# A change to a kernel

A Trainium2 kernel in Tile for eight cores. Each change is traced through the code before it is run; then its result is given, and at the end why.

## The inputs

From the reference program:

~~~python
D_MODEL = 2048
BATCH = 1
SEQ = 512
DEPTH = 1
HEAD_DIM = 64
N_HEADS_A = 16
N_HEADS_B = 16
N_KV_B = 2
REP_B = N_HEADS_B // N_KV_B
D_A = N_HEADS_A * HEAD_DIM
D_B = N_HEADS_B * HEAD_DIM
D_KV_B = N_KV_B * HEAD_DIM
D_MIX = D_A + D_B
IN_COLS = 3 * D_A + D_B + 2 * D_KV_B
N_ALIBI = N_HEADS_A + N_HEADS_B
DILATED_CFG = ((128, 1), (512, 4), (2048, 16))
SWA_WINDOW = 128
BLK = 128
D_FF = -(-(8 * D_MODEL) // (3 * 256)) * 256
EPS = 1e-6
kernel_name = "hybrid_dilated_swa_sink_alibi"
_drawn_inputs = setup_float32
def setup_float32(seed: int = 0) -> dict:
    key = jax.random.key(0)
    ks = jax.random.split(key, 12)
    f32 = jnp.float32
    x = jax.random.normal(ks[0], (BATCH, SEQ, D_MODEL), f32)
    attn_norm = 1.0 + 0.05 * jax.random.normal(ks[1], (DEPTH, D_MODEL), f32)
    w_in = jax.random.normal(ks[2], (DEPTH, D_MODEL, IN_COLS), f32) * D_MODEL ** -0.5
    sinks = 0.5 * jax.random.normal(ks[3], (DEPTH, N_HEADS_B), f32)
    out_norm_a = 1.0 + 0.05 * jax.random.normal(ks[4], (DEPTH, D_A), f32)
    out_norm_b = 1.0 + 0.05 * jax.random.normal(ks[5], (DEPTH, D_B), f32)
    w_out = jax.random.normal(ks[6], (DEPTH, D_MIX, D_MODEL), f32) * D_MIX ** -0.5
    ffn_norm = 1.0 + 0.05 * jax.random.normal(ks[7], (DEPTH, D_MODEL), f32)
    w_gate = jax.random.normal(ks[8], (DEPTH, D_MODEL, D_FF), f32) * D_MODEL ** -0.5
    w_up = jax.random.normal(ks[9], (DEPTH, D_MODEL, D_FF), f32) * D_MODEL ** -0.5
    w_down = jax.random.normal(ks[10], (DEPTH, D_FF, D_MODEL), f32) * D_FF ** -0.5
    final_norm = 1.0 + 0.05 * jax.random.normal(ks[11], (D_MODEL,), f32)
    return {"x": x, "attn_norm": attn_norm, "w_in": w_in, "sinks": sinks,
            "out_norm_a": out_norm_a, "out_norm_b": out_norm_b, "w_out": w_out,
            "ffn_norm": ffn_norm, "w_gate": w_gate, "w_up": w_up, "w_down": w_down,
            "final_norm": final_norm}
def setup_float32(seed=0):
    import zlib
    import numpy as np
    out = dict(_drawn_inputs(seed))
    spreads = {}
    factors = {}
    for name, (base, spread) in spreads.items():
        noise = np.random.default_rng([zlib.crc32(name.encode()), seed]).standard_normal(out[name].shape)
        drawn = base * np.exp(spread * noise) if base else spread * noise
        out[name] = __import__('jax').numpy.asarray(drawn.astype(out[name].dtype))
    for name, factor in factors.items():
        out[name] = (out[name] * factor).astype(out[name].dtype)
    return out
def setup_inputs():
    return {k: jnp.asarray(v).astype(jnp.bfloat16) for k, v in setup_float32(0).items()}
~~~

## The kernel

This version passes the check below.

~~~python
import contextlib
import numpy as np
from concourse import mybir
import concourse.bass as bass
from concourse.masks import make_identity
ALL = ("core_a", "core_b", "hbm")
BF = mybir.dt.bfloat16
F32 = mybir.dt.float32
F32R = mybir.dt.float32r
ACT = mybir.ActivationFunctionType
ALU = mybir.AluOpType
AX = mybir.AxisListType
ET = mybir.EngineType
EPS = 1e-6
NEG = -1e30
D = 2048
def input_shard_spec():
    return {
        "sinks": (None, ALL),
        "out_norm_a": (None, ALL),
        "out_norm_b": (None, ALL),
        "w_out": (None, None, ALL),
        "ffn_norm": (None, ALL),
        "w_gate": (None, None, ALL),
        "w_up": (None, None, ALL),
        "w_down": (None, None, ALL),
        "final_norm": (ALL,),
    }
def tables():
    p = np.arange(128)[:, None]
    j = np.arange(512)[None, :]
    dist = 384 + p - j
    mult = ((dist <= 128).astype(np.float64) + (dist % 4 == 0) + (dist % 16 == 0)) * (dist >= 0)
    lnm = np.where(mult > 0, np.log(np.maximum(mult, 1e-9)), NEG).astype(np.float32)
    idx = np.arange(32, dtype=np.float64)
    s = np.exp2(-8.0 * (idx + 1.0) / 32)
    sa, sb = s[0::2], s[1::2]
    sl = np.stack([[-sa[2 * c], -sa[2 * c + 1], -sb[2 * c], -sb[2 * c + 1]] for c in range(8)])
    return lnm, np.broadcast_to(sl[:, None, :], (8, 128, 4)).astype(np.float32).copy()
def weave(dense, light):
    n, m = len(dense), len(light)
    i = 0
    for j, f in enumerate(light):
        f()
        upto = (j + 1) * n // m
        while i < upto:
            dense[i]()
            i += 1
    while i < n:
        dense[i]()
        i += 1
def kernel(tc, ins, outs):
    nc = tc.nc
    G = [list(range(8))]
    x = ins["x"][0]
    w_in = ins["w_in"][0]
    out = outs[0][0]
    lnm_np, sl_np = tables()
    lnm_d = nc.inline_tensor(lnm_np, name="lnm")
    sl_d = nc.inline_tensor(sl_np, name="slopes")
    def after(later, earlier):
        tc.add_manual_dep(later.ins, earlier.ins.name,
                          mybir.DependencyInfo(mybir.DependencyClass.Sync, mybir.DependencyReason.DATA), reason="order")
    with contextlib.ExitStack() as st:
        st.enter_context(tc.manual_schedule(engines={ET.PE, ET.DVE, ET.Activation, ET.Pool, ET.SP}))
        pool = st.enter_context(tc.sbuf_pool(name="sb", bufs=1))
        rot = st.enter_context(tc.sbuf_pool(name="rot", bufs=3))
        attn_cm = tc.sbuf_pool(name="attn", bufs=1, side="right")
        attn = attn_cm.__enter__()
        psum = st.enter_context(tc.psum_pool(name="ps", bufs=1))
        upl = st.enter_context(tc.sbuf_pool(name="upl", bufs=2))
        early_cm = tc.sbuf_pool(name="early", bufs=1)
        early = early_cm.__enter__()
        nbufs = {"mm": 3, "S": 2, "PT": 2, "po": 1}
        def bank(tag, shape, dt=F32):
            return psum.tile(shape, dt, tag=tag, name=tag, bufs=nbufs[tag])
        GX = pool.tile([128, 4, 8, 260], BF, name="GX")
        G2 = pool.tile([128, 4, 8, 258], BF, name="G2")
        AC = pool.tile([128, 2, 5, 8, 256], BF, name="AC")
        AR = pool.tile([128, 2, 4, 256], BF, name="AR")
        wd = pool.tile([128, 6, 8, 256], BF, name="wd")
        wdf = wd[:].rearrange("p j r f -> p (j r f)")
        acf = AC[:].rearrange("p h j r f -> p (h j r f)")
        xT = wdf[:, 0:8192].rearrange("p (k s) -> p k s", k=16)
        xs = [wdf[:, 8192:10240], wdf[:, 10240:12288], acf[:, 0:2048], acf[:, 2048:4096]]
        wkv = acf[:, 4096:8192].rearrange("p (k c) -> p k c", k=16)
        g2f = G2[:].rearrange("p t r f -> p (t r f)")
        gxf = GX[:].rearrange("p i r f -> p (i r f)")
        cc = st.enter_context(
            tc.collective(replica_groups=G, shared_outs=[t[:] for t in (GX, G2, AC, AR)], sems=26)
        )
        sems = list(cc.sems)
        def bcast(dst, src, pattern, sizes=None):
            sem = sems.pop(0)
            inc = cc.remote_dma_broadcast_einops(dst.bitcast(F32), src.bitcast(F32), remote_sem=sem, repeat=pattern,
                                                 sizes=sizes)
            trig = cc.last_trigger
            cc.wait_inc(sem, inc, acquire=[dst])
            return trig
        xv = x.rearrange("(t p) d -> p t d", p=128)
        wA = [g2f[:, 4128 + 2048 * i:4128 + 2048 * i + 2048].rearrange("p (k c) -> p k c", k=16) for i in range(2)]
        wA.append(acf[:, 16896:18944].rearrange("p (k c) -> p k c", k=16))
        wA.append(acf[:, 10240:12288].rearrange("p (k c) -> p k c", k=16))
        wv = w_in.rearrange("(k p) c -> p k c", p=128)
        gains = early.tile([16, 128], BF, name="gains")
        gain2 = early.tile([4, 128], BF, name="gain2")
        aux = AR[:].rearrange("p h b f -> p (h b f)").bitcast(F32)
        lnm, dist = aux[:, 0:512], aux[:, 512:1024]
        slc = pool.tile([128, 4], F32, name="slc")
        snk = pool.tile([128, 2], BF, name="snk")
        def ld_x(t):
            nc.sync.dma_start(out=xs[t], in_=xv[:, t, :])
        def ld_wa(kc):
            for i in range(3):
                nc.sync.dma_start(out=wA[i][:, 4 * kc:4 * kc + 4, :],
                                  in_=wv[:, 4 * kc:4 * kc + 4, bass.ds(pid * 128 + 1024 * i, 128)])
        nc.scalar.dma_start(out=gains[0:16, :], in_=ins["attn_norm"][0].rearrange("(k p) -> k p", p=128))
        nc.scalar.dma_start(out=gain2[0:1, :], in_=ins["out_norm_a"][:, :])
        nc.scalar.dma_start(out=gain2[1:2, :], in_=ins["out_norm_b"][:, :])
        nc.scalar.dma_start(out=gain2[2:4, :], in_=ins["ffn_norm"][0].rearrange("(k p) -> k p", p=128))
        ld_x(0)
        ld_x(1)
        pid = nc.sync.partition_id()
        ld_wa(0)
        ld_x(2)
        ld_x(3)
        ld_wa(1)
        nc.sync.dma_start(out=slc[:], in_=sl_d[bass.ds(pid, 1), :, :].rearrange("o p f -> (o p) f"))
        nc.sync.dma_start(out=snk[:], in_=ins["sinks"][:, :].to_broadcast([128, 2]))
        ld_wa(2)
        ld_wa(3)
        nc.sync.dma_start(out=lnm[:, 256:512], in_=lnm_d[:, 256:512])
        for kc in range(2):
            nc.sync.dma_start(out=wkv[:, 8 * kc:8 * kc + 8, :], in_=wv[:, 8 * kc:8 * kc + 8, 4096:4352])
        for kc in range(2):
            nc.sync.dma_start(out=wA[3][:, 8 * kc:8 * kc + 8, :],
                              in_=wv[:, 8 * kc:8 * kc + 8, bass.ds(pid * 128 + 3072, 128)])
        nc.sync.dma_start(out=lnm[:, 0:256], in_=lnm_d[:, 0:256])
        wo = pool.tile([128, 16, 256], BF, name="wo")
        xo = pool.tile([128, 4, 256], BF, name="xo")
        gf = pool.tile([128, 256], BF, name="gf")
        def ld_wo(q, gate=None):
            d = nc.sync.dma_start(out=wo[:, 8 * q:8 * q + 8, :],
                                  in_=ins["w_out"][0].rearrange("(k p) c -> p k c", p=128)[:, 8 * q:8 * q + 8, :])
            if gate is not None:
                after(d, gate)
        ld_wo(0)
        wgu = {}
        def ld_up(n, b, gate, p=pool, qs=(0, 1)):
            lo = min(256 * b, 448)
            if (n, b) not in wgu:
                wgu[n, b] = p.tile([128, 16, 256], BF, name=f"{n}{b}", bufs=1)
            for q in qs:
                d = nc.sync.dma_start(out=wgu[n, b][:, 8 * q:8 * q + 8, :],
                                      in_=ins[n][0].rearrange("(k p) c -> p k c", p=128)[:, 8 * q:8 * q + 8, lo:lo + 256])
                after(d, gate)
        warm = pool.tile([128, 512], BF, name="warm")
        nc.vector.memset(warm[:], 0.5)
        idb = pool.tile([128, 128], BF, name="idb")
        make_identity(nc, idb[:])
        idf = pool.tile([128, 128], F32, name="idf")
        make_identity(nc, idf[:])
        onf = pool.tile([128, 128], F32, name="onf")
        nc.vector.memset(onf[:], 1.0)
        onr = pool.tile([128, 128], F32R, name="onr")
        nc.vector.tensor_copy(out=onr[:], in_=onf[:])
        onb = pool.tile([128, 1], BF, name="onb")
        nc.vector.memset(onb[:], 1.0)
        mhalf = pool.tile([128, 4], F32, name="mhalf")
        nc.vector.memset(mhalf[:], -0.5)
        gc = pool.tile([128, 4], F32, name="gc")
        gcb = pool.tile([128, 16], BF, name="gcb")
        gcf = pool.tile([128, 16], F32, name="gcf")
        mhs = pool.tile([128, 1], F32, name="mhs")
        epst = pool.tile([128, 1], F32, name="epst")
        nc.vector.memset(epst[:], EPS)
        def rstd_from(dst, src, n):
            w = int(np.prod(dst.shape[1:]))
            nc.gpsimd.tensor_scalar(out=dst, in0=src, scalar1=1.0 / n, scalar2=EPS, op0=ALU.mult, op1=ALU.add)
            nc.gpsimd.tensor_tensor(out=dst, in0=dst, in1=mhalf[:, 0:w], op=ALU.pow)
        def diag(rstd, n):
            dg = rot.tile([128, n, 128], F32R, name="dg", bufs=2)
            for t in range(n):
                nc.vector.tensor_scalar(out=dg[:, t, :], in0=idf[:], scalar1=rstd[:, t:t + 1], scalar2=None,
                                        op0=ALU.mult)
            return dg
        def bc_diag(dst, dg, n):
            ps = bank("S", [128, 128 * n])
            for t in range(n):
                nc.tensor.matmul(ps[:, t * 128:(t + 1) * 128], onr[:], dg[:, t, :], start=True, stop=True)
            nc.scalar.copy(out=dst, in_=ps[:])
        def bc_rows(dst, rstd, n):
            bc_diag(dst, diag(rstd, n), n)
        nc.gpsimd.iota(dist, pattern=[[-1, 512]], base=384, channel_multiplier=1,
                       allow_small_or_imprecise_dtypes=True)
        mA = [attn.tile([128, 512], F32, name=f"mA{h}") for h in range(2)]
        mB = [attn.tile([128, 256], F32, name=f"mB{h}") for h in range(2)]
        nsk = pool.tile([128, 2], F32, name="nsk")
        LB0 = [attn.tile([128, 129], F32, name=f"LBz{h}") for h in range(2)]
        LB = [[attn.tile([128, 257], F32, name=f"LB{h}{i}") for i in range(2)] for h in range(2)]
        def biases():
            nc.vector.tensor_scalar(out=nsk[:], in0=snk[:], scalar1=-1.0, scalar2=None, op0=ALU.mult)
            for h in range(2):
                nc.vector.tensor_copy(out=LB0[h][:, 128:129], in_=nsk[:, h:h + 1])
                for i in range(2):
                    nc.vector.tensor_copy(out=LB[h][i][:, 256:257], in_=nsk[:, h:h + 1])
                nc.vector.tensor_scalar(out=mB[h][:], in0=dist[:, 256:512], scalar1=slc[:, 2 + h:3 + h], scalar2=None,
                                        op0=ALU.mult)
                nc.gpsimd.affine_select(out=mB[h][:], in_=mB[h][:], compare_op=ALU.is_ge, fill=NEG, base=128,
                                        pattern=[[-1, 256]], channel_multiplier=1)
                nc.gpsimd.affine_select(out=mB[h][:], in_=mB[h][:], compare_op=ALU.is_ge, fill=NEG, base=-1,
                                        pattern=[[1, 256]], channel_multiplier=-1)
        def bias_a(c):
            cs = slice(256 * c, 256 * c + 256)
            for h in range(2):
                nc.vector.scalar_tensor_tensor(out=mA[h][:, cs], in0=dist[:, cs], scalar=slc[:, h:h + 1],
                                               in1=lnm[:, cs], op0=ALU.mult, op1=ALU.add)
        ssq = pool.tile([128, 4, 4], F32, name="ssq")
        rstd1 = pool.tile([128, 4], F32, name="rstd1")
        r1bc = attn.tile([128, 512], F32, name="r1bc")
        qT, kT, vA = [attn.tile([128, 512], BF, name=n) for n in ("qTa", "kTa", "vA")]
        qTb, kTb = [attn.tile([128, 512], BF, name=n) for n in ("qTb", "kTb")]
        vB = attn.tile([128, 256], BF, name="vB")
        acc = {}
        def x_tr(t, kh, act=False, tag="PT"):
            def f():
                tp = bank(tag, [128, 8, 128], BF)
                for k in range(8):
                    nc.tensor.transpose(tp[:, k, :], xs[t][:, (8 * kh + k) * 128:(8 * kh + k + 1) * 128], idb[:])
                if act:
                    for k in range(8):
                        nc.scalar.mul(xT[:, 8 * kh + k, t * 128:(t + 1) * 128], tp[:, k, :],
                                      gcf[:, 8 * kh + k:8 * kh + k + 1])
                    return
                nc.vector.tensor_tensor(out=xT[:, 8 * kh:8 * kh + 8, t * 128:(t + 1) * 128], in0=tp[:],
                                        in1=gcb[:, 8 * kh:8 * kh + 8].unsqueeze(2).to_broadcast([128, 8, 128]),
                                        op=ALU.mult)
            return f
        def x_sq(t, q, n):
            w = D // n
            junk = acf[:, 14848:16896]
            nc.scalar.activation(out=junk[:, 0:w], in_=xs[t][:, q * w:(q + 1) * w], func=ACT.Square,
                                 accum_out=ssq[:, t, q:q + 1])
        def x_rstd(hf, n):
            ts = slice(2 * hf, 2 * hf + 2)
            if n == 1:
                rstd_from(rstd1[:, ts], ssq[:, ts, 0], D)
            else:
                nc.vector.reduce_sum(out=rstd1[:, ts], in_=ssq[:, ts, 0:n], axis=AX.X)
                rstd_from(rstd1[:, ts], rstd1[:, ts], D)
        def qk_a(kc, hf, part=None):
            k0, k1 = {None: (0, 4), 0: (0, 2), 1: (2, 4)}[part]
            def f():
                if kc == 0 and k0 == 0:
                    acc["qk", hf] = bank("mm", [128, 2, 256])
                qk = acc["qk", hf]
                for k in range(4 * kc + k0, 4 * kc + k1):
                    r = xT[:, k, 256 * hf:256 * hf + 256]
                    nc.tensor.matmul(qk[:, 0, :], wA[0][:, k, :], r, start=k == 0, stop=k == 15, skip_group_check=True)
                    nc.tensor.matmul(qk[:, 1, :], wA[1][:, k, :], r, start=False, stop=k == 15, skip_group_check=True)
            return f
        def ev_qk(hf):
            qk = acc["qk", hf]
            hs = slice(256 * hf, 256 * hf + 256)
            nc.vector.scalar_tensor_tensor(out=qT[:, hs], in0=qk[:, 0, :], scalar=0.125, in1=r1bc[:, hs],
                                           op0=ALU.mult, op1=ALU.mult)
            nc.vector.tensor_tensor(out=kT[:, hs], in0=qk[:, 1, :], in1=r1bc[:, hs], op=ALU.mult)
        def v_a(kc, hf, part=None):
            k0, k1 = {None: (0, 4), 0: (0, 2), 1: (2, 4)}[part]
            def f():
                if kc == 0 and k0 == 0:
                    acc["v", hf] = bank("mm", [128, 2, 128])
                v = acc["v", hf]
                for k in range(4 * kc + k0, 4 * kc + k1):
                    for t in range(2):
                        nc.tensor.matmul(v[:, t, :], xT[:, k, 256 * hf + t * 128:256 * hf + (t + 1) * 128],
                                         wA[2][:, k, :], start=(k == 0 and t == 0), stop=k == 15,
                                         skip_group_check=True)
            return f
        def ev_v(hf):
            for t in range(2):
                nc.scalar.mul(vA[:, 256 * hf + t * 128:256 * hf + (t + 1) * 128], acc["v", hf][:, t, :],
                              rstd1[:, 2 * hf + t:2 * hf + t + 1])
        wg = acf[:, 12288:14336].rearrange("p (k i c) -> p k i c", k=16, i=2)
        xg = acf[:, 8192:10240].rearrange("p (k c) -> p k c", k=16)
        KVR = acf[:, 18944:20480].rearrange("p (r f) -> p r f", r=8)
        rg = pool.tile([128, 1], F32, name="rg")
        kk = early.tile([128, 2, 64], BF, name="kk")
        kvs = early.tile([128, 192], BF, name="kvs")
        def kv_prep(kc):
            ks = slice(8 * kc, 8 * kc + 8)
            for i in range(2):
                nc.gpsimd.tensor_copy(out=wg[:, ks, i, :], in_=wkv[:, ks, bass.ds(grp * 64 + 128 * i, 64)])
        def kv_x():
            nc.gpsimd.tensor_copy(out=xg, in_=xT[:, :, bass.ds(tok * 128, 128)])
        def kv_mm(k0):
            def f():
                if k0 == 0:
                    acc["kv"] = bank("mm", [128, 128])
                for k in range(k0, k0 + 8):
                    nc.tensor.matmul(acc["kv"][:], xg[:, k, :], wg[:, k, :, :].rearrange("p a b -> p (a b)"),
                                     start=k == 0, stop=k == 15)
            return f
        def kv_ev():
            p = acc["kv"]
            nc.vector.tensor_scalar(out=kk[:], in0=p[:, 0:64].unsqueeze(1).to_broadcast([128, 2, 64]),
                                    scalar1=rg[:], scalar2=None, op0=ALU.mult)
            nc.scalar.mul(kvs[:, 128:192], p[:, 64:128], rg[:])
        def kv_send():
            tp = bank("PT", [128, 128], BF)
            nc.tensor.transpose(tp[:], kk[:].rearrange("p a b -> p (a b)"), idb[:])
            nc.vector.tensor_copy(out=kvs[:, 0:128], in_=tp[:])
            bcast(KVR, kvs[:], "R p f -> S p R f")
        def kv_recv():
            nc.gpsimd.tensor_copy(out=kTb[:].rearrange("p (t f) -> p t f", t=4), in_=KVR[:, bass.ds(grp * 4, 4), 0:128])
            nc.gpsimd.tensor_copy(out=vB[:].rearrange("p (t f) -> p t f", t=4), in_=KVR[:, bass.ds(grp * 4, 4), 128:192])
        def q_b(c, hf):
            def f():
                hs = slice(256 * hf, 256 * hf + 256)
                if c == 0:
                    acc["qb"] = bank("mm", [128, 256])
                for k in range(4 * c, 4 * c + 4):
                    nc.tensor.matmul(acc["qb"][:], wA[3][:, k, :], xT[:, k, hs], start=k == 0, stop=k == 15)
                if c == 3:
                    nc.vector.scalar_tensor_tensor(out=qTb[:, hs], in0=acc["qb"][:], scalar=0.125, in1=r1bc[:, hs],
                                                   op0=ALU.mult, op1=ALU.mult)
            return f
        trig = {}
        def attention(is_a, hf):
            q, k, v = (qT, kT, vA) if is_a else (qTb, kTb, vB)
            go, gcol = (0, 0) if is_a else (2, 1)
            st8 = {}
            def s1(t):
                def f():
                    k0 = 0 if is_a else max(0, t - 1)
                    nb = t + 1 - k0
                    nk = nb * 128
                    nm = rot.tile([128, 2], F32, name="nm", bufs=4)
                    ss = rot.tile([128, 2], F32, name="ss", bufs=4)
                    sps, Ls, Ps = [], [], []
                    for h in range(2):
                        hp = slice(64 * h, 64 * h + 64)
                        sp = bank("S", [128, 512])
                        nc.tensor.matmul(sp[:, 0:nk], q[hp, t * 128:(t + 1) * 128], k[hp, k0 * 128:k0 * 128 + nk],
                                         start=True, stop=True)
                        sps.append(sp)
                    for h in range(2):
                        if is_a:
                            L = attn.tile([128, 512], F32, name="L", bufs=3)
                            bias, init, ne = mA[h][:, 512 - nk:512], 3e38, nk
                        else:
                            L = LB0[h] if t == 0 else LB[h][t % 2]
                            bias, init, ne = mB[h][:, 256 - nk:256], nsk[:, h:h + 1], nk + 1
                        nc.vector.tensor_tensor_reduce(out=L[:, 0:nk], in0=sps[h][:, 0:nk], in1=bias, scale=-1.0,
                                                       scalar=init, op0=ALU.add, op1=ALU.min,
                                                       accum_out=nm[:, h:h + 1])
                        P = attn.tile([128, 513], BF, name="P", bufs=4)
                        nc.scalar.activation(out=P[:, 0:ne], in_=L[:, 0:ne], func=ACT.Exp, bias=nm[:, h:h + 1],
                                             scale=-1.0, accum_out=ss[:, h:h + 1])
                        Ps.append(P)
                    st8[t] = (k0, nb, nk, Ps, ss)
                return f
            def s1b(t):
                def f():
                    k0, nb, nk, Ps, ss = st8[t]
                    nc.vector.reciprocal(out=ss[:], in_=ss[:])
                    Pns = []
                    for h in range(2):
                        Pn = attn.tile([128, 512], BF, name="Pn", bufs=4)
                        nc.vector.tensor_scalar(out=Pn[:, 0:nk], in0=Ps[h][:, 0:nk], scalar1=ss[:, h:h + 1],
                                                scalar2=None, op0=ALU.mult)
                        Pns.append(Pn)
                    st8[t] = (k0, nb, nk, Pns)
                return f
            def s2(t):
                def f():
                    k0, nb, nk, Ps = st8[t]
                    pt = bank("PT", [128, 2, nk], BF)
                    for h in range(2):
                        for b in range(nb):
                            nc.tensor.transpose(pt[:, h, b * 128:(b + 1) * 128], Ps[h][:, b * 128:(b + 1) * 128], idb[:])
                    pts = attn.tile([128, 2, 512], BF, name="pts", bufs=2)
                    (nc.scalar.copy if t == 3 and is_a else nc.vector.tensor_copy)(out=pts[:, :, 0:nk], in_=pt[:])
                    st8[t] = (k0, nb, pts)
                return f
            def s3(t):
                def f():
                    k0, nb, pts = st8[t]
                    if t % 2 == 0:
                        st8["sq"] = attn.tile([128, 256], BF, name="sq", bufs=2)
                        st8["sd"] = attn.tile([128, 2, 130], BF, name="sd", bufs=4)
                    sq, sd = st8["sq"], st8["sd"]
                    po = bank("po", [128, 128])
                    for h in range(2):
                        hp = slice(64 * h, 64 * h + 64)
                        for b in range(nb):
                            kb = k0 + b
                            vv = (v[:, kb * 128 + 64 * h:kb * 128 + 64 * h + 64] if is_a
                                  else v[:, kb * 64:kb * 64 + 64])
                            nc.tensor.matmul(po[hp, :], vv, pts[:, h, b * 128:(b + 1) * 128], start=b == 0,
                                             stop=b == nb - 1)
                    i = t % 2
                    nc.scalar.activation(out=sq[:, 128 * i:128 * i + 128], in_=po[:], func=ACT.Square)
                    nc.scalar.mul(sd[:, i, 0:128], po[:], gc[:, gcol:gcol + 1])
                return f
            def s4():
                sq, sd = st8["sq"], st8["sd"]
                pq = bank("po", [128, 2])
                for i in range(2):
                    nc.tensor.matmul(pq[:, i:i + 1], sq[:, 128 * i:128 * i + 128], onb[:], start=True, stop=True)
                trig[is_a, hf] = nc.scalar.copy(out=sd[:, :, 128:130].bitcast(F32).rearrange("p t o -> p (t o)"),
                                                in_=pq[:])
                gw = GX[:, go + hf, :, :]
                bcast(gw, sd[:].rearrange("p t f -> p (t f)"), "R p f -> S p R f")
            return {"s1": s1, "s1b": s1b, "s2": s2, "s3": s3, "s4": s4}
        x1 = pool.tile([128, 4, 256], F32, name="x1")
        rab = pool.tile([128, 2, 4], F32, name="rab")
        def w_out(hf):
            st8 = {}
            def part(t, i):
                def f():
                    if i == 1:
                        st8[1, t] = bank("mm", [128, 256])
                    elif t % 2 == 0:
                        st8[0] = bank("mm", [128, 2, 256])
                    dst = st8[1, t][:] if i == 1 else st8[0][:, t % 2, :]
                    for r in range(8):
                        o = 130 * (t % 2)
                        nc.tensor.matmul(dst, GX[:, 2 * i + hf, r, o:o + 128], wo[:, 8 * i + r, :], start=r == 0,
                                         stop=r == 7)
                return f
            def stats(i):
                def f():
                    for t in (2 * hf, 2 * hf + 1):
                        o = 130 * (t % 2) + 128
                        nc.vector.reduce_sum(out=rab[:, i, t:t + 1],
                                             in_=GX[:, 2 * i + hf, :, o:o + 2].bitcast(F32).rearrange("p r o -> p (r o)"), axis=AX.X)
                    ts = slice(2 * hf, 2 * hf + 2)
                    rstd_from(rab[:, i, ts], rab[:, i, ts], 1024)
                return f
            def fin_a(t):
                def f():
                    nc.vector.scalar_tensor_tensor(out=x1[:, t, :], in0=st8[0][:, t % 2, :], scalar=rab[:, 0, t:t + 1],
                                                   in1=xo[:, t, :], op0=ALU.mult, op1=ALU.add)
                return f
            def finx(t):
                def f():
                    x1b = rot.tile([128, 256], BF, name="x1b", bufs=2)
                    nc.vector.scalar_tensor_tensor(out=x1b[:], in0=st8[1, t][:], scalar=rab[:, 1, t:t + 1],
                                                   in1=x1[:, t, :], op0=ALU.mult, op1=ALU.add)
                    st8["x", t] = x1b
                return f
            def fint(t):
                def f():
                    x1b = st8["x", t]
                    s2 = rot.tile([128, 258], BF, name="s2", bufs=4)
                    junk = rot.tile([128, 256], BF, name="junk", bufs=2)
                    nc.scalar.activation(out=junk[:, 0:256], in_=x1b[:], func=ACT.Square,
                                         accum_out=s2[:, 256:258].bitcast(F32))
                    tp = bank("S" if t == 1 else "PT", [128, 256], BF)
                    for c in range(2):
                        nc.tensor.transpose(tp[:, c * 128:(c + 1) * 128], x1b[:, c * 128:(c + 1) * 128], idb[:])
                    for c in range(2):
                        if hf == 0:
                            g = nc.scalar.mul(s2[:, c * 128:(c + 1) * 128], tp[:, c * 128:(c + 1) * 128], gc[:, 2 + c:3 + c])
                        else:
                            g = nc.vector.tensor_scalar(out=s2[:, c * 128:(c + 1) * 128], in0=tp[:, c * 128:(c + 1) * 128],
                                                    scalar1=gc[:, 2 + c:3 + c], scalar2=None, op0=ALU.mult)
                    trig["x1", t] = g
                    bcast(G2[:, t, :, :], s2[:], "R p f -> S p R f")
                return f
            def finr(t):
                nc.vector.scalar_tensor_tensor(out=x1[:, t, :], in0=st8[1, t][:], scalar=rab[:, 1, t:t + 1],
                                               in1=x1[:, t, :], op0=ALU.mult, op1=ALU.add)
            a, b = 2 * hf, 2 * hf + 1
            return {"A": [part(a, 0), part(b, 0)], "SA": stats(0), "FA": [fin_a(a), fin_a(b)], "SB": stats(1),
                    "B": [part(a, 1), part(b, 1)], "X": [finx(a), finx(b)], "T": [fint(a), fint(b)],
                    "R": lambda: (finr(a), finr(b))}
        rstd2 = pool.tile([128, 4], F32, name="rstd2")
        r2bc = pool.tile([128, 2, 256], F32, name="r2bc")
        def up_stats(hf):
            for t in (2 * hf, 2 * hf + 1):
                nc.vector.reduce_sum(out=rstd2[:, t:t + 1],
                                     in_=G2[:, t, :, 256:258].bitcast(F32).rearrange("p r o -> p (r o)"), axis=AX.X)
            ts = slice(2 * hf, 2 * hf + 2)
            rstd_from(rstd2[:, ts], rstd2[:, ts], D)
            box = []
            return (lambda: box.append(diag(rstd2[:, ts], 2))), (lambda: bc_diag(r2bc[:, hf, :], box[0], 2))
        def up(j, hf):
            st8 = {}
            def rhs(k):
                return G2[:, 2 * hf:2 * hf + 2, k // 2, (k % 2) * 128:(k % 2) * 128 + 128]
            def mm(i, k0):
                def f():
                    if i == 0 and k0 == 0:
                        st8["p"] = bank("mm", [128, 2, 256] if j < 5 else [128, 1, 256])
                    lo = 64 if j == 4 else (j % 2) * 128
                    w = wgu["wr"] if j == 5 else wgu[("w_gate", "w_up")[i], j // 2]
                    for k in range(k0, k0 + 8):
                        lw = w[:, k, :] if j == 5 else w[:, k, lo:lo + 128]
                        nc.tensor.matmul(st8["p"][:, i, :].rearrange("p (t f) -> p t f", t=2), lw, rhs(k),
                                         start=k == 0, stop=k == 15)
                return f
            def mt(i, t):
                def f():
                    if t == 0 and i == 0:
                        st8["p"] = bank("mm", [128, 2, 256])
                    for k in range(16):
                        nc.tensor.matmul(st8["p"][:, i, t * 128:t * 128 + 128], wgu[("w_gate", "w_up")[i], 0][:, k, 0:128],
                                         G2[:, t, k // 2, (k % 2) * 128:(k % 2) * 128 + 128], start=k == 0,
                                         stop=k == 15)
                return f
            def fin():
                p = st8["p"]
                n = 128 if j < 5 else 64
                sl = upl.tile([128, 256], BF, name="sl")
                ac = upl.tile([128, 256], BF, name="ac", bufs=3)
                if j < 5:
                    gs = upl.tile([128, 2, 256], F32, name="gs")
                    nc.vector.tensor_tensor(out=gs[:], in0=p[:],
                                            in1=r2bc[:, hf:hf + 1, :].to_broadcast([128, 2, 256]), op=ALU.mult)
                    g, u = gs[:, 0, :], gs[:, 1, :]
                else:
                    gs = upl.tile([128, 2, 256], F32, name="gs")
                    nc.vector.tensor_tensor(out=gs[0:64, 0, :], in0=p[0:64, 0, :], in1=r2bc[0:64, hf, :], op=ALU.mult)
                    nc.vector.tensor_tensor(out=gs[0:64, 1, :], in0=p[64:128, 0, :], in1=r2bc[64:128, hf, :],
                                            op=ALU.mult)
                    g, u = gs[0:64, 0, :], gs[0:64, 1, :]
                nc.scalar.activation(out=sl[0:n], in_=g, func=ACT.Silu)
                nc.vector.tensor_tensor(out=ac[0:n], in0=sl[0:n], in1=u, op=ALU.mult)
                if j < 5:
                    bcast(AC[:, hf, j, :, :], ac[:], "R p f -> S p R f")
                else:
                    bcast(AR[:, hf, :, :], ac[0:64], "R (a b) f -> S (R a) b f", {"a": 16, "b": 4})
            ps = [mm(0, 0), mm(0, 8)] + ([mm(1, 0), mm(1, 8)] if j < 5 else [])
            if (j, hf) == (0, 0):
                ps = [mt(0, 0), mt(1, 0), mt(0, 1), mt(1, 1)]
            return ps + [fin]
        rf = pool.tile([128, 4], F32, name="rf")
        def down(t, hs=(0,)):
            ts = slice((t % 2) * 128, (t % 2) * 128 + 128)
            for h in hs:
                c0, w = ((0, 192), (192, 64))[h] if t == 3 else (0, 256)
                cs = slice(c0, c0 + w)
                pd = bank("mm", [128, w])
                for j in range(5):
                    for r in range(8):
                        nc.tensor.matmul(pd[:], AC[:, t // 2, j, r, ts], wd[:, j, r, cs], start=(j == 0 and r == 0),
                                         stop=False)
                for b in range(4):
                    nc.tensor.matmul(pd[:], AR[:, t // 2, b, ts], wd[:, 5, b, cs], start=False, stop=b == 3)
                x2 = lp.tile([128, w], F32, name=f"x2{w}")
                s3 = lp.tile([128, w + 2], BF, name=f"s3{w}")
                ds, ss = (slice(2, w + 2), slice(0, 2)) if w == 192 else (slice(0, w), slice(w, w + 2))
                nc.vector.tensor_tensor(out=x2[:], in0=pd[:], in1=x1[:, t, cs], op=ALU.add)
                junk = rot.tile([128, 256], BF, name="junk", bufs=2)
                trig["sq", t] = nc.scalar.activation(out=junk[:, 0:w], in_=x2[:], func=ACT.Square,
                                                     accum_out=s3[:, ss].bitcast(F32))
                nc.vector.tensor_tensor(out=s3[:, ds], in0=x2[:], in1=gf[:, cs], op=ALU.mult)
                xr = gxf[:, 2064 * t:2064 * t + (2080 if t == 3 else 2064)].rearrange("p (r f) -> p r f", r=8)
                dst = xr if t < 3 else xr[:, :, 0:194] if h == 0 else xr[:, :, 194:260]
                bcast(dst, s3[:], "R p f -> S p R f")
        def finish(t):
            r = rf[:, t:t + 1]
            if t < 3:
                xr = gxf[:, 2064 * t:2064 * t + 2064].rearrange("p (r f) -> p r f", r=8)
                nc.vector.reduce_sum(out=r, in_=xr[:, :, 256:258].bitcast(F32).rearrange("p r o -> p (r o)"), axis=AX.X)
            else:
                xr = gxf[:, 6192:8272].rearrange("p (r f) -> p r f", r=8)
                xf = gxf[:, 6192:8272].bitcast(F32).rearrange("p (r f) -> p r f", r=8)
                nc.vector.reduce_sum(out=r, in_=xf[:, :, 0:130:129], axis=AX.XY)
            nc.scalar.activation(out=r, in_=r, func=ACT.Sqrt, scale=1.0 / D, bias=epst[:])
            nc.vector.reciprocal(out=r, in_=r)
        def finish_out(t):
            r = rf[:, t:t + 1]
            w = 258 if t < 3 else 260
            xr = gxf[:, 2064 * t:2064 * t + 8 * w].rearrange("p (r f) -> p r f", r=8)
            d = 0 if t < 3 else 2
            n = 1 if t < 3 else 4
            for g in range(n):
                ot = lp.tile([128, 8 // n, 256], BF, name=f"ot{n}", bufs=max(2, n))
                nc.vector.tensor_scalar(out=ot[:], in0=xr[:, 8 // n * g:8 // n * g + 8 // n, d:d + 256], scalar1=r,
                                        scalar2=None, op0=ALU.mult)
                last = nc.sync.dma_start(out=out[t * 128:(t + 1) * 128, 2048 // n * g:2048 // n * g + 2048 // n],
                                         in_=ot[:].rearrange("p r c -> p (r c)"))
            return last
        def dummy(n):
            def f():
                ps = bank("po", [128, 512])
                for _ in range(n):
                    nc.tensor.matmul(ps[:], warm[:, 0:128], warm[:], start=True, stop=True)
            return f
        ppid = nc.gpsimd.partition_id()
        grp = ppid // 4
        tok = ppid % 4
        dummy(6)()
        gps = bank("S", [128, 16], BF)
        nc.tensor.transpose(gps[:], gains[:], idb[0:16, 0:16])
        nc.vector.tensor_copy(out=gcb[:], in_=gps[:])
        nc.vector.tensor_copy(out=gcf[:], in_=gps[:])
        x_tr(0, 0)()
        x_tr(0, 1, True, "S")()
        x_tr(1, 0)()
        x_tr(1, 1, False, "S")()
        x_sq(0, 0, 1)
        x_sq(1, 0, 1)
        qk_a(0, 0)()
        v_a(0, 0)()
        x_rstd(0, 1)
        x_tr(2, 0)()
        x_tr(2, 1, False, "S")()
        x_tr(3, 0, True)()
        x_tr(3, 1, False, "S")()
        x_sq(2, 0, 1)
        gps2 = bank("po", [128, 4], BF)
        nc.tensor.transpose(gps2[:], gain2[:], idb[0:4, 0:4])
        nc.vector.tensor_copy(out=gc[:], in_=gps2[:])
        kv_x()
        dg0 = diag(rstd1[:, 0:2], 2)
        biases()
        qk_a(1, 0)()
        v_a(1, 0)()
        qk_a(0, 1)()
        bc_diag(r1bc[:, 0:256], dg0, 2)
        x_sq(3, 0, 1)
        x_rstd(1, 1)
        qk_a(2, 0)()
        v_a(2, 0)()
        nc.gpsimd.tensor_copy(out=rg[:], in_=rstd1[:, bass.ds(tok, 1)])
        kv_prep(0)
        kv_prep(1)
        qk_a(3, 0)()
        ev_qk(0)
        bias_a(1)
        v_a(3, 0)()
        ev_v(0)
        A = [attention(True, h) for h in range(2)]
        B = [attention(False, h) for h in range(2)]
        w0, w1 = w_out(0), w_out(1)
        def S(X, n, t):
            X[t // 2][n](t)()
        qk_a(1, 1)()
        S(A, "s1", 0)
        qk_a(2, 1, 0)()
        S(A, "s1", 1)
        qk_a(2, 1, 1)()
        S(A, "s1b", 0)
        qk_a(3, 1, 0)()
        S(A, "s2", 0)
        S(A, "s1b", 1)
        kv_mm(0)()
        S(A, "s3", 0)
        S(A, "s2", 1)
        kv_mm(8)()
        kv_ev()
        S(A, "s3", 1)
        qk_a(3, 1, 1)()
        kv_send()
        dg1 = diag(rstd1[:, 2:4], 2)
        q_b(0, 0)()
        A[0]["s4"]()
        ld_wo(1, trig[True, 0])
        nc.sync.dma_start(out=xo[:], in_=xv[:, :, bass.ds(pid * 256, 256)])
        ld_up("w_gate", 0, trig[True, 0])
        q_b(1, 0)()
        bc_diag(r1bc[:, 256:512], dg1, 2)
        bias_a(0)
        q_b(2, 0)()
        q_b(3, 0)()
        kv_recv()
        v_a(0, 1)()
        S(B, "s1", 0)
        v_a(1, 1)()
        S(B, "s1", 1)
        S(B, "s1b", 0)
        v_a(2, 1)()
        v_a(3, 1)()
        S(B, "s2", 0)
        S(B, "s1b", 1)
        q_b(0, 1)()
        S(B, "s3", 0)
        ev_v(1)
        S(B, "s2", 1)
        ev_qk(1)
        q_b(1, 1)()
        S(B, "s3", 1)
        q_b(2, 1)()
        B[0]["s4"]()
        ld_up("w_up", 0, trig[False, 0])
        nc.sync.dma_start(out=gf[:], in_=ins["final_norm"][:].rearrange("(o c) -> o c", o=1).to_broadcast([128, 256]))
        S(A, "s1", 2)
        w0["SA"]()
        w0["A"][0]()
        S(A, "s1", 3)
        w0["A"][1]()
        w0["B"][0]()
        w0["SB"]()
        w0["FA"][0]()
        w0["FA"][1]()
        S(A, "s1b", 2)
        w0["B"][1]()
        w0["X"][0]()
        w0["X"][1]()
        w0["T"][0]()
        q_b(3, 1)()
        w0["T"][1]()
        ld_up("w_gate", 1, trig["x1", 1])
        S(A, "s1b", 3)
        S(A, "s2", 2)
        S(A, "s2", 3)
        S(A, "s3", 2)
        S(B, "s1", 2)
        U = {(j, h): up(j, h) for h in range(2) for j in range(6)}
        u = U[0, 0]
        u[0]()
        S(A, "s3", 3)
        S(B, "s1", 3)
        w0["R"]()
        S(B, "s1b", 2)
        u[1]()
        A[1]["s4"]()
        ld_up("w_up", 1, trig[True, 1])
        us = up_stats(0)
        u[2]()
        S(B, "s2", 2)
        S(B, "s1b", 3)
        u[3]()
        us[0]()
        S(B, "s3", 2)
        S(B, "s2", 3)
        us[1]()
        w1["SA"]()
        w1["A"][0]()
        S(B, "s3", 3)
        nc.scalar.activation(out=mhs[:], in_=onf[:, 0:1], func=ACT.Silu)
        w1["A"][1]()
        B[1]["s4"]()
        u[4]()
        w1["FA"][0]()
        w1["FA"][1]()
        u = U[1, 0]
        u[0]()
        u[1]()
        early_cm.__exit__(None, None, None)
        attn_cm.__exit__(None, None, None)
        lp = st.enter_context(tc.sbuf_pool(name="lp", bufs=2, side="right", reuse_waits="tile"))
        wgu["wr"] = wr = lp.tile([128, 16, 128], BF, name="wr", bufs=1)
        ld_up("w_gate", 2, trig[False, 1], lp)
        ld_up("w_up", 2, trig[False, 1], lp)
        u[2]()
        w1["SB"]()
        u[3]()
        u[4]()
        w1["B"][0]()
        w1["B"][1]()
        w1["X"][0]()
        w1["X"][1]()
        u = U[2, 0]
        u[0]()
        w1["T"][0]()
        w1["T"][1]()
        w1["R"]()
        for f in u[1:]:
            f()
        nc.gpsimd.tensor_copy(out=wr[:, :, 0:64], in_=wgu["w_gate", 2][:, :, 192:256])
        nc.gpsimd.tensor_copy(out=wr[:, :, 64:128], in_=wgu["w_up", 2][:, :, 192:256])
        wdv = ins["w_down"][0].rearrange("(r f) c -> r f c", r=8)
        for r in range(8):
            d = nc.sync.dma_start(out=wd[:, 0:5, r, :], in_=wdv[r, 0:640, :].rearrange("(j p) c -> p j c", p=128))
            after(d, trig["x1", 3])
        for r in range(8):
            d = nc.sync.dma_start(out=wd[16 * r:16 * r + 16, 5, 0:4, :],
                                  in_=wdv[r, 640:704, :].rearrange("(a b) c -> a b c", b=4))
        for j in range(3, 6):
            for f in U[j, 0]:
                f()
            if j == 3:
                us = up_stats(1)
                us[0]()
            if j == 4:
                us[1]()
        for j in range(6):
            for f in U[j, 1]:
                f()
        nc.scalar.activation(out=mhs[:], in_=onf[:, 0:1], func=ACT.Sqrt)
        down(0)
        down(1)
        finish(0)
        finish_out(0)
        down(2)
        finish(1)
        finish_out(1)
        down(3, (0,))
        finish(2)
        down(3, (1,))
        after(finish_out(2), trig["sq", 3])
        finish(3)
        finish_out(3)
~~~

## The check

Each version is built for the chip and then run in the instruction-level simulator with its race detector on. The run must end, and the outputs must be finite and agree with the reference within bounds. A version can fail by a data race, a semaphore race, a deadlock, NaN or inf, wrong values, a read of memory that it has not written, or a refusal by the build. The simulator fills memory that was never written with NaN and refuses most reads of bytes that still belong to an earlier tile. Tile gives a tile its slot at its first write; tiles of one tag take their slots in the order in which the code first writes them, while other ready work may be reordered; a deadlock over slots is found when the kernel is built.

## Change 1, to the kernel above

~~~diff
--- before.py
+++ after.py
@@ -154,8 +154,8 @@
                 d = nc.sync.dma_start(out=wgu[n, b][:, 8 * q:8 * q + 8, :],
                                       in_=ins[n][0].rearrange("(k p) c -> p k c", p=128)[:, 8 * q:8 * q + 8, lo:lo + 256])
                 after(d, gate)
-        warm = pool.tile([128, 512], BF, name="warm")
-        nc.vector.memset(warm[:], 0.5)
+        warm = gxf[:, 0:512]
+        nc.vector.memset(warm, 0.5)
         idb = pool.tile([128, 128], BF, name="idb")
         make_identity(nc, idb[:])
         idf = pool.tile([128, 128], F32, name="idf")
@@ -218,9 +218,14 @@
         ssq = pool.tile([128, 4, 4], F32, name="ssq")
         rstd1 = pool.tile([128, 4], F32, name="rstd1")
         r1bc = attn.tile([128, 512], F32, name="r1bc")
-        qT, kT, vA = [attn.tile([128, 512], BF, name=n) for n in ("qTa", "kTa", "vA")]
-        qTb, kTb = [attn.tile([128, 512], BF, name=n) for n in ("qTb", "kTb")]
-        vB = attn.tile([128, 256], BF, name="vB")
+        qT, kT, qTb = [attn.tile([128, 512], BF, name=n) for n in ("qTa", "kTa", "qTb")]
+        kTb = [attn.tile([128, 512], BF, name=f"kTb{h}") for h in range(2)]
+        vA, vB = [attn.tile([128, 4, 192], BF, name=n) for n in ("vA", "vB")]
+        def zeros():
+            nc.gpsimd.memset(vA[:], 0.0)
+            nc.gpsimd.memset(vB[:], 0.0)
+            nc.gpsimd.memset(kTb[0][64:128, :], 0.0)
+            nc.gpsimd.memset(kTb[1][0:64, :], 0.0)
         acc = {}
         def x_tr(t, kh, act=False, tag="PT"):
             def f():
@@ -279,7 +284,8 @@
             return f
         def ev_v(hf):
             for t in range(2):
-                nc.scalar.mul(vA[:, 256 * hf + t * 128:256 * hf + (t + 1) * 128], acc["v", hf][:, t, :],
+                nc.scalar.mul(vA[:, 2 * hf + t, :].rearrange("p (a b) -> p a b", a=3)[:, 0:3:2, :],
+                              acc["v", hf][:, t, :].rearrange("p (a b) -> p a b", a=2),
                               rstd1[:, 2 * hf + t:2 * hf + t + 1])
         wg = acf[:, 12288:14336].rearrange("p (k i c) -> p k i c", k=16, i=2)
         xg = acf[:, 8192:10240].rearrange("p (k c) -> p k c", k=16)
@@ -311,9 +317,14 @@
             nc.tensor.transpose(tp[:], kk[:].rearrange("p a b -> p (a b)"), idb[:])
             nc.vector.tensor_copy(out=kvs[:, 0:128], in_=tp[:])
             bcast(KVR, kvs[:], "R p f -> S p R f")
-        def kv_recv():
-            nc.gpsimd.tensor_copy(out=kTb[:].rearrange("p (t f) -> p t f", t=4), in_=KVR[:, bass.ds(grp * 4, 4), 0:128])
-            nc.gpsimd.tensor_copy(out=vB[:].rearrange("p (t f) -> p t f", t=4), in_=KVR[:, bass.ds(grp * 4, 4), 128:192])
+        def kv_recv(hf):
+            ts = slice(2 * hf, 2 * hf + 2)
+            src = KVR[:, bass.ds(grp * 4 + 2 * hf, 2), :]
+            for h in range(2):
+                hp = slice(64 * h, 64 * h + 64)
+                nc.gpsimd.tensor_copy(out=kTb[h][hp, :].rearrange("p (t f) -> p t f", t=4)[:, ts, :],
+                                      in_=src[hp, :, 0:128])
+            nc.gpsimd.tensor_copy(out=vB[:, ts, 64:128], in_=src[:, :, 128:192])
         def q_b(c, hf):
             def f():
                 hs = slice(256 * hf, 256 * hf + 256)
@@ -341,8 +352,9 @@
                     for h in range(2):
                         hp = slice(64 * h, 64 * h + 64)
                         sp = bank("S", [128, 512])
-                        nc.tensor.matmul(sp[:, 0:nk], q[hp, t * 128:(t + 1) * 128], k[hp, k0 * 128:k0 * 128 + nk],
-                                         start=True, stop=True)
+                        ks = slice(k0 * 128, k0 * 128 + nk)
+                        lq, rk = (q[hp], k[hp, ks]) if is_a else (q[:], k[h][:, ks])
+                        nc.tensor.matmul(sp[:, 0:nk], lq[:, t * 128:(t + 1) * 128], rk, start=True, stop=True)
                         sps.append(sp)
                     for h in range(2):
                         if is_a:
@@ -391,14 +403,15 @@
                         st8["sd"] = attn.tile([128, 2, 130], BF, name="sd", bufs=4)
                     sq, sd = st8["sq"], st8["sd"]
                     po = bank("po", [128, 128])
+                    tiled = is_a and t == 3
                     for h in range(2):
-                        hp = slice(64 * h, 64 * h + 64)
+                        hp = slice(64 * h, 64 * h + 64) if tiled else slice(0, 128)
+                        o = (128 if tiled else 64) * h if is_a else 64 - 64 * h
+                        w = 64 if tiled else 128
                         for b in range(nb):
-                            kb = k0 + b
-                            vv = (v[:, kb * 128 + 64 * h:kb * 128 + 64 * h + 64] if is_a
-                                  else v[:, kb * 64:kb * 64 + 64])
-                            nc.tensor.matmul(po[hp, :], vv, pts[:, h, b * 128:(b + 1) * 128], start=b == 0,
-                                             stop=b == nb - 1)
+                            nc.tensor.matmul(po[hp, :], v[:, k0 + b, o:o + w], pts[:, h, b * 128:(b + 1) * 128],
+                                             start=b == 0 and (tiled or h == 0),
+                                             stop=b == nb - 1 and (tiled or h == 1))
                     i = t % 2
                     nc.scalar.activation(out=sq[:, 128 * i:128 * i + 128], in_=po[:], func=ACT.Square)
                     nc.scalar.mul(sd[:, i, 0:128], po[:], gc[:, gcol:gcol + 1])
@@ -540,7 +553,7 @@
         def down(t, hs=(0,)):
             ts = slice((t % 2) * 128, (t % 2) * 128 + 128)
             for h in hs:
-                c0, w = ((0, 192), (192, 64))[h] if t == 3 else (0, 256)
+                c0, w = ((0, 160), (160, 96))[h] if t == 3 else (0, 256)
                 cs = slice(c0, c0 + w)
                 pd = bank("mm", [128, w])
                 for j in range(5):
@@ -551,14 +564,14 @@
                     nc.tensor.matmul(pd[:], AR[:, t // 2, b, ts], wd[:, 5, b, cs], start=False, stop=b == 3)
                 x2 = lp.tile([128, w], F32, name=f"x2{w}")
                 s3 = lp.tile([128, w + 2], BF, name=f"s3{w}")
-                ds, ss = (slice(2, w + 2), slice(0, 2)) if w == 192 else (slice(0, w), slice(w, w + 2))
+                ds, ss = (slice(2, w + 2), slice(0, 2)) if w == 160 else (slice(0, w), slice(w, w + 2))
                 nc.vector.tensor_tensor(out=x2[:], in0=pd[:], in1=x1[:, t, cs], op=ALU.add)
                 junk = rot.tile([128, 256], BF, name="junk", bufs=2)
                 trig["sq", t] = nc.scalar.activation(out=junk[:, 0:w], in_=x2[:], func=ACT.Square,
                                                      accum_out=s3[:, ss].bitcast(F32))
                 nc.vector.tensor_tensor(out=s3[:, ds], in0=x2[:], in1=gf[:, cs], op=ALU.mult)
                 xr = gxf[:, 2064 * t:2064 * t + (2080 if t == 3 else 2064)].rearrange("p (r f) -> p r f", r=8)
-                dst = xr if t < 3 else xr[:, :, 0:194] if h == 0 else xr[:, :, 194:260]
+                dst = xr if t < 3 else xr[:, :, 0:162] if h == 0 else xr[:, :, 162:260]
                 bcast(dst, s3[:], "R p f -> S p R f")
         def finish(t):
             r = rf[:, t:t + 1]
@@ -588,10 +601,11 @@
             def f():
                 ps = bank("po", [128, 512])
                 for _ in range(n):
-                    nc.tensor.matmul(ps[:], warm[:, 0:128], warm[:], start=True, stop=True)
+                    nc.tensor.matmul(ps[:], warm[:, 0:128], warm, start=True, stop=True)
             return f
         ppid = nc.gpsimd.partition_id()
         grp = ppid // 4
+        zeros()
         tok = ppid % 4
         dummy(6)()
         gps = bank("S", [128, 16], BF)
@@ -667,7 +681,8 @@
         bias_a(0)
         q_b(2, 0)()
         q_b(3, 0)()
-        kv_recv()
+        kv_recv(0)
+        kv_recv(1)
         v_a(0, 1)()
         S(B, "s1", 0)
         v_a(1, 1)()
@@ -700,13 +715,13 @@
         S(A, "s1b", 2)
         w0["B"][1]()
         w0["X"][0]()
+        S(A, "s1b", 3)
         w0["X"][1]()
         w0["T"][0]()
         q_b(3, 1)()
+        S(A, "s2", 2)
         w0["T"][1]()
         ld_up("w_gate", 1, trig["x1", 1])
-        S(A, "s1b", 3)
-        S(A, "s2", 2)
         S(A, "s2", 3)
         S(A, "s3", 2)
         S(B, "s1", 2)
~~~

### Trace

1. Hunks in order.
 - `warm` becomes `gxf[:, 0:512]`, inside shared tile `GX`.
 - `vA`, `vB` become [128,4,192]; `kTb` becomes two [128,512] tiles; `zeros()` is new.
 - `ev_v` scatters into thirds 0 and 2 of `vA`.
 - `kv_recv(hf)` fills `kTb[h][hp]` and `vB[:, ts, 64:128]`.
 - `s1` contracts over 128 partitions for B.
 - `s3` accumulates both heads into all of `po`, except `tiled`.
 - `down(3)` splits 160/96 rather than 192/64.
 - `zeros()` is called early on Pool; `kv_recv` is called twice; A's `s1b(3)` and `s2(2)` move earlier.

2. `warm` locally. `gxf` is defined long before its use, and `nc.vector.memset(warm, 0.5)` fills columns 0:512. `dummy(6)` is the only reader: stationary `warm[:, 0:128]`, moving `warm`, both bf16 SBUF. Tile orders the memset before the matmuls. The 0.5s cannot survive: the broadcast into `GX[:, 0, :, :]` covers 0:2080.

3. `warm` remotely. Can a peer's first broadcast into `GX[:, 0]` (from `A[0]["s4"]`) land while a slow core still runs `dummy(6)`? The sender's `s4` precedes its `kv_recv`, so no received data orders it. The other early uses of shared tiles (`xs` in `AC`, `wA` in `G2`, `lnm` in `AR`) meet peer writes only after data exchanges, so they do not settle this. What is left is the collective: `shared_outs` names `GX`, each `bcast` names `dst`, and a collective emits ready signals that its peers wait for. If the signal for this `dst` follows local accesses to it, memset and dummies are covered. The exact placement of that signal is not in the printed lines, so some risk remains.

4. Space: the total is near the limit, so it is summed, tiles rounded to 32 bytes per partition.
 - `pool`: GX 16640, G2 16512, AC 40960, AR 4096, wd 24576, wo 8192, xo 2048, gf 512, identities and ones 1792, four `wgu` tiles 32768, x1 and r2bc 6144, small tiles 576: 154816.
 - `rot`: dg 2048, nm and ss 256, x1b 1024, s2 2176, junk 1024: 6528.
 - `upl`: 1024 + 1536 + 4096 = 6656. `early`: 256 + 256 + 256 + 384 = 1152.
 - `attn`: mA 4096, mB 2048, LB0 1088, LB 4224, r1bc 2048, three q/k tiles 3072, kTb 2048, vA and vB 3072, L 6144, P 4224, Pn 4096, pts 4096, sq 1024, sd 2176: 43456.
 - Sum 212608. The Trainium skill's SBUF page gives about 208 KiB usable, leaving a few hundred bytes at most. Keeping the old 1024-byte `warm` would have exceeded the usable space. A hidden constant allocation of more than that would break it; none is printed.
 - Later, `lp` holds about 39 KB where 43456 + 1152 bytes were released.

5. `vA` and head placement. `ev_v` views 192 as 3×64, and `0:3:2` selects thirds 0 and 2; the source is 2×64, so shapes are [128,2,64] on both sides. Columns are head0, zero, head1. In `s3`, h=0 has o=0, w=128: head0 then zeros, so `po` rows 64:128 get +0. h=1 has o=64: zeros then head1. For `tiled`, o is 0 and 128 with w=64 into 64-row halves: correct heads.

6. `vB`: data sit in 64:128. h=0 gives o=64: v, zero. h=1 gives o=0: zero, v. Largest end is 64+128=192, in bounds. The zeros come from `nc.gpsimd.memset(vB[:], 0.0)`, so no NaN enters a product.

7. PSUM flags. Untiled: start only at b=0,h=0, stop only at b=nb-1,h=1. For A t=0, nb=1: start on h=0, add on h=1. For t=2, nb=3: one start and five adds. B t=3: nb=2, one start and three adds. All matmuls write the same 128×128, so no second start clears a partial sum. In `tiled` the two starts touch rows 0:64 and 64:128, whole quadrants apart, and clear separate zero regions by the PSUM page of the Trainium skill.

8. Scores for B. `kTb[0]` has keys in 0:64 and zeros in 64:128, `kTb[1]` the reverse. `kk` duplicates k, so `KVR` rows 0:64 and 64:128 both hold it. `q[:]` holds finite values in both halves, so the unwanted head contributes zero. For t=0, `ks`=0:128; for t=3, 256:512. Memset halves and received halves are disjoint.

9. `kv_recv`: hf=0 reads slots grp*4+0..1, hf=1 grp*4+2..3; grp=1 ends at 7, inside 8. Copies are [64,2,128] to [64,2,128] and [128,2,64] to [128,2,64]. Pool touches only SBUF here. Both calls precede `S(B,"s1",0)`, and the cross-engine waits are Tile's. Does consecutive Pool work cross cores' partitions? Where such work touches the same bytes, Tile adds the wait.

10. `down(3)`. h=0: `ss`=0:2, `ds`=2:162, `dst` 0:162. h=1: `ds`=0:96, `ss`=96:98, `dst` 162:260. The data become contiguous 2:258, matching d=2. Statistics land at bf16 0 and 258, float words 0 and 129, matching `0:130:129`. All widths are even for the F32 bitcast, and the test `w == 160` matches. Tags x2160, x296, s3160 and s396 collide with nothing. Semaphore count: 1+4+4+12+5=26, unchanged.

11. Moved steps. `s1b(3)` follows `s1(3)`; `s2(2)` follows `s1b(2)`. `Pn` has four buffers: B's first four are consumed by `s2(0)` and `s2(1)`, then A takes four, and B's next pair comes after A's two `s2`. `pts` has two, both freed by B's `s3` earlier. `PT` now goes T0, then A `s2(2)`, while T1 uses tag `S` since t==1. DVE runs `s1b(3)` before `X[1]`; it needs only the ACT Exp of `s1(3)`, issued earlier. No cycle appears.

12. Weighing. Layouts, flags and slots close. The riskiest new access is `warm` in `GX`: the collective over `shared_outs` and the `bcast` into `GX[:, go + hf, :, :]`, with its ready signal, is what keeps peers off until the dummies end. A race there is the main alternative, the thin SBUF margin next. The forecast is that the version passes.

Verdict before the run: it passes the check (chance of passing: 71 in 100).

### Result

The version failed with a data race.

~~~text
concourse.bass_interp.WorkerRaceCondition: Worker process crashed during simulation: 1 (exit code 1), 3 (exit code 1), 4 (exit code 1), 5 (exit code 1), 6 (exit code 1), 7 (exit code 1), 8 (exit code 1)
Worker 1 raised bass_rust.RaceCondition: Multi-core race on GX_114: prior op issued by core 0, current op issued by core 1 (detected on core 0)
WRITE(GX_114) without proper synchronization with prior op READ(GX_114) which is core 0 PE instruction #12, but this WRITE is only synchronized with core 0 PE instructions through #0.
Prior Instruction I-227 :  PE Matmult out=[dt.float32@po_221_set:[[512, 128], [1, 512]]] in=[dt.bfloat16@GX_114_set:[[8320, 128], [1, 512]], dt.bfloat16@GX_114_set:[[8320, 128], [1, 128]]] start_tensor_calc=True stop_tensor_calc=True tile_size=(128, 128) tile_position=(0, 0) ldweights=False  update:S[PE_88]+=6 layer=timed_kernel
Current Instruction I-576 :  PL RemoteDMABroadcastHostgenTriggerAnt wait:S[Activation_88]>=33 out=[dt.float32@GX_114_set:[[4160, 128], [1, 1040]]] in=[dt.float32@sd_525_set:[[130, 128], [1, 130]]] contiguous_bytes=520 remote_sem=102 remote_sem_name=collective_1_88 local_sem_update=SyncUpdate(sync_type='semaphore', id=141, ant_name='DMAHOSTGEN2_88', update_mode='sem-add-imm', update_value=16, update_reg=None) src_stride_d=0 src_stride_i=262144 src_stride_j=0 dst_stride_s=520 dst_stride_i=262144 dst_stride_j=0 dim_i=128 dim_j=1 dst_shared=False cce=0 cce_dtype=0 replica_group_size=8 port_peer_on [cut]
Prior Instruction Traceback:
File "kernel.py", line 610, in kernel
dummy(6)()
File "kernel.py", line 604, in f
nc.tensor.matmul(ps[:], warm[:, 0:128], warm, start=True, stop=True)
Current Instruction Traceback:
File "kernel.py", line 675, in kernel
A[0]["s4"]()
~~~

## Trying a fix

The message sets core 0's PE matmul I-227, a read of `GX` columns 0:512 by `dummy(6)()`, against core 1's broadcast I-576 from `A[0]["s4"]()`, whose `out` is `GX[:, 0]`, columns 0:2080. That write is ordered only after core 0's PE #0, and the read is #12. I-576 waits for core 1's own `Activation_88`. The `s4` call precedes `kv_recv`, so no data from core 0 has to reach core 1 first, and `cc.wait_inc` guards only local uses. `warm = gxf[:, 0:512]` set this off. The repair needs local scratch at no added space. The first columns of `wd` serve: no peer writes `wd`, and `xT` fills them only after the dummies. The inputs parked in `G2`, `AC` and `AR` are overwritten only after data exchanges, and `KVR` holds none.

~~~diff
--- before.py
+++ after.py
@@ -155,5 +155,5 @@
                                       in_=ins[n][0].rearrange("(k p) c -> p k c", p=128)[:, 8 * q:8 * q + 8, lo:lo + 256])
                 after(d, gate)
-        warm = gxf[:, 0:512]
+        warm = wdf[:, 0:512]
         nc.vector.memset(warm, 0.5)
         idb = pool.tile([128, 128], BF, name="idb")
~~~

`wdf[:, 0:512]` is bf16 in a local tile, so a peer cannot write it. The loads of `xs[0]` and `xs[1]` start at column 8192; the first `xT` write follows transposes queued behind the dummies. The sum stays at 212608 bytes, since `wd` already exists. The run stopped at the first `GX` broadcast, so a fault in the padded heads, the moved steps or the 160/96 split could still show. Their slots and offsets close in the trace, which favours a pass. Chance of passing: 87 in 100.

The patched version passed the check.

The run confirms that moving `warm` out of `GX` clears the race, and that no second fault of the padded heads, the moved steps or the 160/96 split shows in this check; the patched version was not run on a chip. The patch cures the fault: it adds no wait between cores and no space, and keeps the whole change except the choice of `GX` as the place of `warm`.

## Why change 1 failed

The rule comes from the run and from what `wait_inc` holds: a peer's write needs a chain from the receiver's last local access to the sender, and `acquire=[dst]` holds the receiver's later accesses, not the peer's write. In the earlier passing kernel `warm` was its own tile, so nothing touched these bytes of `GX` before the pushes.

On a chip only the checker objects to the reported pair: the read fills a `po` bank whose result is never used. The memset would overwrite pushed data only if core 0 lagged past core 1's whole `s4` path; not run.

The trace in hindsight. Step 3 found the right pair and correctly wrote that "no received data orders it". It then leaned on "a collective emits ready signals that its peers wait for", though no printed line puts such a signal after the memset and the dummies, and step 12 made that the closing reason. Step 2's "The 0.5s cannot survive" rests on the same missing order: nothing puts a peer's push after the memset.

The printed `bcast` holds only a send, `cc.last_trigger` and `cc.wait_inc(sem, inc, acquire=[dst])`; none announces that the receiver's buffer is free.

Step 3 also noted that early local uses of `AC`, `G2` and `AR` meet peer writes only after data exchanges. That was the clue: the kernel takes its ordering from received data, and before the change the first pushes, to `KVR` and `GX[:, 0]`, went to bytes nothing had used.

The recounts hold: 212608 bytes in step 4, 26 semaphores in step 10. The margin in step 4 is not exceeded, since the version built and ran, and the pass of the patched version shows no second fault behind the first.

To carry over. When scratch data moves into a buffer that peers push to, find each sender's first push to those bytes and require a chain, through data the sender has received or a signal it waits for, from each receiver's last local access to that send.
